# A change to a kernel

A Trainium2 kernel in Tile for eight cores. Each change is traced through the code before it is run; then its result is given, and at the end why.

## The inputs

From the reference program:

~~~python
D_MODEL = 2048
BATCH = 1
SEQ = 256
DEPTH = 1
CHUNK = 64
HEAD_DIM = 64
A_Q_HEADS = D_MODEL // 2 // HEAD_DIM
A_KV_HEADS = A_Q_HEADS // 8
A_GROUP = A_Q_HEADS // A_KV_HEADS
A_WINDOW = 128
A_WINDOW_CHUNKS = A_WINDOW // CHUNK
B_HEADS = D_MODEL // 2 // HEAD_DIM
B_LEFT_CHUNKS = 8
B_REL_CLIP = 256
T5_BUCKETS = 32
T5_MAX_DIST = 128
D_FF = -(-8 * D_MODEL // (3 * 256)) * 256
A_QW = A_Q_HEADS * HEAD_DIM
A_KVW = A_KV_HEADS * HEAD_DIM
B_W = B_HEADS * HEAD_DIM
IN_COLS = A_QW + 2 * A_KVW + 3 * B_W + 2 * D_MODEL
EPS = 1e-6
NEG = -1e30
kernel_name = 'hybrid_swa_sink_chunk_relbias_block'
_drawn_inputs = setup_float32
def setup_float32(seed: int = 0) -> dict:
    key = jax.random.key(0)
    ks = jax.random.split(key, 17)
    def nrm(k, shape, scale):
        return jax.random.normal(k, shape, jnp.float32) * scale
    return {
        'x': nrm(ks[0], (BATCH, SEQ, D_MODEL), 1.0),
        'norm_mix_g': 1.0 + nrm(ks[1], (DEPTH, D_MODEL), 0.02),
        'w_in': nrm(ks[2], (DEPTH, D_MODEL, IN_COLS), D_MODEL ** -0.5),
        'q_norm_a': 1.0 + nrm(ks[3], (DEPTH, HEAD_DIM), 0.02),
        'k_norm_a': 1.0 + nrm(ks[4], (DEPTH, HEAD_DIM), 0.02),
        'sink_a': nrm(ks[5], (DEPTH, A_Q_HEADS), 1.0),
        't5_bias': nrm(ks[6], (T5_BUCKETS, A_Q_HEADS), 0.3),
        'q_norm_b': 1.0 + nrm(ks[7], (DEPTH, HEAD_DIM), 0.02),
        'k_norm_b': 1.0 + nrm(ks[8], (DEPTH, HEAD_DIM), 0.02),
        'rel_bias_b': nrm(ks[9], (DEPTH, B_HEADS, 2 * B_REL_CLIP + 1), 0.3),
        'w_branch_a': nrm(ks[10], (DEPTH, A_QW, D_MODEL), A_QW ** -0.5),
        'w_branch_b': nrm(ks[11], (DEPTH, B_W, D_MODEL), B_W ** -0.5),
        'w_out': nrm(ks[12], (DEPTH, D_MODEL, D_MODEL), D_MODEL ** -0.5),
        'norm_ffn_g': 1.0 + nrm(ks[13], (DEPTH, D_MODEL), 0.02),
        'w_ffn_gate': nrm(ks[14], (DEPTH, D_MODEL, D_FF), D_MODEL ** -0.5),
        'w_ffn_up': nrm(ks[15], (DEPTH, D_MODEL, D_FF), D_MODEL ** -0.5),
        'w_ffn_down': nrm(ks[16], (DEPTH, D_FF, D_MODEL), D_FF ** -0.5),
    }
def setup_float32(seed=0):
    import zlib
    import numpy as np
    out = dict(_drawn_inputs(seed))
    spreads = {}
    factors = {'norm_mix_g': 8.0,
     'q_norm_a': 8.0,
     'k_norm_a': 8.0,
     'sink_a': 8.0,
     'q_norm_b': 8.0,
     'k_norm_b': 8.0,
     'norm_ffn_g': 3.788}
    for name, (base, spread) in spreads.items():
        noise = np.random.default_rng([zlib.crc32(name.encode()), seed]).standard_normal(out[name].shape)
        drawn = base * np.exp(spread * noise) if base else spread * noise
        out[name] = __import__('jax').numpy.asarray(drawn.astype(out[name].dtype))
    for name, factor in factors.items():
        out[name] = (out[name] * factor).astype(out[name].dtype)
    return out
def setup_inputs():
    return {k: jnp.asarray(v).astype(jnp.bfloat16) for k, v in setup_float32(0).items()}
~~~

## The kernel

This version passes the check below.

~~~python
import ml_dtypes
import numpy as np
import concourse.bass as bass
from concourse import mybir
AX = ("core_a", "core_b", "hbm")
BF = mybir.dt.bfloat16
F16 = mybir.dt.float16
F32 = mybir.dt.float32
I32 = mybir.dt.int32
ALU = mybir.AluOpType
ACT = mybir.ActivationFunctionType
XY = mybir.AxisListType
ET = mybir.EngineType
EPS = 1e-6
NEG = -1e30
def input_shard_spec():
    return {
        "w_branch_a": (None, None, AX),
        "w_branch_b": (None, None, AX),
        "w_out": (None, None, AX),
        "w_ffn_gate": (None, None, AX),
        "w_ffn_up": (None, None, AX),
        "w_ffn_down": (None, None, AX),
        "norm_ffn_g": (None, AX),
    }
def _bucket_onehot():
    rel = np.arange(-256, 128)
    nb, max_exact = 16, 8
    ret = (rel > 0).astype(np.int32) * nb
    n = np.abs(rel)
    large = max_exact + (
        np.log(np.maximum(n, 1) / max_exact) / np.log(128 / max_exact) * (nb - max_exact)
    ).astype(np.int32)
    large = np.minimum(large, nb - 1)
    b = ret + np.where(n < max_exact, n, large)
    return (b[None, :] == np.arange(32)[:, None]).astype(ml_dtypes.bfloat16)
def _masks():
    m = np.zeros((2, 128, 256), np.float32)
    m[0, :64, 192:] = NEG
    m[1, :64, 192:] = NEG
    m[1, :64, :64] = NEG
    m[1, 64:, :128] = NEG
    return m[:, ::-1].astype(ml_dtypes.bfloat16)
def kernel(tc, ins, outs):
    nc = tc.nc
    PE, DVE, AC, PL, SP = nc.tensor, nc.vector, nc.scalar, nc.gpsimd, nc.sync
    G = [list(range(8))]
    out = outs[0]
    eye = np.eye(128, dtype=np.float32)
    c_ident = nc.inline_tensor(
        np.concatenate([eye, eye[::-1]], 1).astype(ml_dtypes.bfloat16), name="c_ident"
    )
    c_onehot = nc.inline_tensor(_bucket_onehot(), name="c_onehot")
    c_masks = nc.inline_tensor(_masks(), name="c_masks")
    fl = np.zeros((8, 2), np.float32)
    fl[:4, 0] = 1.0
    fl[4:, 1] = 1.0
    c_flags = nc.inline_tensor(fl, name="c_flags")
    e_dram = nc.dram_tensor("e_dram", [4, 384], BF)
    def ids(e):
        pid = e.partition_id()
        a = pid // 4
        g = pid % 4
        return pid, a, g
    def within(v, lo, hi):
        return nc.s_assert_within(
            v, lo, hi,
            skip_runtime_bounds_check_because="one of the two terms is always zero: pid // 4 is 0 or 1",
        )
    sp_pid, sp_a, sp_g = ids(SP)
    offq = 1280 + sp_g * 256 - sp_a * 1280
    offk = (1 - sp_a) * (1280 + sp_g * 256) + 1024
    offv = (1 - sp_a) * (2304 + sp_g * 256) + 1024
    dv_pid, dv_a, dv_g = ids(DVE)
    pl_pid, pl_a, pl_g = ids(PL)
    win = ins["w_in"][0].rearrange("(k p) n -> p k n", p=128)
    x = ins["x"][0].rearrange("(t p) d -> p t d", p=128)
    sb = tc.sbuf_pool(name="sb", bufs=1)
    tmp = tc.sbuf_pool(name="tmp", bufs=2)
    ps = tc.psum_pool(name="ps", bufs=1)
    with sb as sb, tmp as tmp, ps as ps, tc.manual_schedule(engines={ET.PE, ET.SP, ET.DVE, ET.Activation}):
        def bank(tag="acc", dt=F32, shape=None, bufs=None):
            return ps.tile(
                shape or [128, 512], dt, tag=tag, name=tag,
                bufs=bufs or {"acc": 4, "tp": 2, "pd": 2}[tag],
            )
        oT_all = sb.tile([128, 8, 2, 256], BF, name="oT_all")
        mT_all = sb.tile([128, 2, 8, 2, 128], BF, name="mT_all")
        hT_all = sb.tile([128, 2, 8, 2, 128], BF, name="hT_all")
        ss_all = sb.tile([128, 8, 2], F32, name="ss_all")
        act_all = sb.tile([128, 5, 8, 256], BF, name="act_all")
        acth_all = sb.tile([128, 9, 256], BF, name="acth_all")
        out_all = sb.tile([128, 2, 8, 256], BF, name="out_all")
        shared = [oT_all, mT_all, hT_all, ss_all, act_all, acth_all, out_all]
        zt = sb.tile([128, 256], BF, name="zt")
        DVE.memset(zt[:], 0.0)
        wz = bank()
        for i in range(13):
            PE.matmul(wz[:, 0:256], zt[:, 0:128], zt[:], start=True, stop=True)
        onesb = sb.tile([128, 1], BF, name="onesb")
        DVE.memset(onesb[:], 1.0)
        warm = sb.tile([128, 1], F32, name="warm")
        DVE.memset(warm[:], 0.0)
        ident2 = sb.tile([128, 256], BF, name="ident2")
        AC.dma_start(out=ident2[:], in_=c_ident[:, :])
        ident = ident2[:, 0:128]
        flip = ident2[:, 128:256]
        par = sb.tile([16, 128], BF, name="par")
        AC.dma_start(out=par[:], in_=ins["norm_mix_g"][0].rearrange("(k p) -> k p", p=128))
        AC.activation(warm[:], warm[:], ACT.Exp)
        xs = sb.tile([128, 2, 2048], BF, name="xs", tag="xs")
        def load_x(j, o=0, n=512):
            cols = slice(j * 512 + o, j * 512 + o + n)
            SP.dma_start(out=xs[:, :, cols], in_=x[:, :, cols])
        load_x(0, 0, 256)
        load_x(0, 256, 256)
        load_x(1)
        wqkv = sb.tile([128, 3, 16, 256], BF, name="wqkv", tag="wqkv")
        def load_sec(s, off, k, n=4):
            return SP.dma_start(
                out=wqkv[:, s, k : k + n, :], in_=win[:, k : k + n, bass.ds(off, 256)]
            )
        load_sec(0, offk, 0)
        load_x(2)
        load_sec(0, offk, 4)
        load_x(3)
        load_sec(0, offk, 8)
        load_sec(0, offk, 12)
        for k in range(0, 16, 4):
            load_sec(1, offq, k)
        load_sec(2, offv, 0)
        load_sec(2, offv, 4)
        flags = sb.tile([128, 2], F32, name="flags")
        PL.dma_start(
            out=flags[:], in_=c_flags[bass.ds(pl_pid, 1), :].partition_broadcast(128)
        )
        t5s = sb.tile([32, 4], BF, name="t5s")
        PL.dma_start(out=t5s[:], in_=ins["t5_bias"][:, bass.ds(pl_g * 4, 4)])
        rbs = sb.tile([4, 384], BF, name="rbs")
        PL.dma_start(out=rbs[:], in_=ins["rel_bias_b"][0, bass.ds(pl_g * 4, 4), 0:384])
        oneh = sb.tile([32, 384], BF, name="oneh")
        PL.dma_start(out=oneh[:], in_=c_onehot[:, :])
        par2 = sb.tile([6, 128], BF, name="par2")
        for i, n in enumerate(("q_norm_a", "k_norm_a", "q_norm_b", "k_norm_b")):
            src = ins[n][0:1, :]
            dup = bass.AP(src.tensor, src.offset, [[64, 1], [0, 2], [1, 64]])
            PL.dma_start(
                out=par2[2 + i : 3 + i, :].rearrange("o (r d) -> o r d", r=2), in_=dup
            )
        PL.dma_start(out=par2[0:2, :], in_=ins["norm_ffn_g"][0].rearrange("(k p) -> k p", p=128))
        hds, kos, vos = [], [], []
        for j in range(4):
            hds.append(DVE.snap(within((1 - dv_a) * j + dv_a * (dv_g // 2), 0, 3)))
            kos.append(DVE.snap(within((1 - dv_a) * (64 * j) + dv_a * (dv_g // 2) * 64, 0, 192)))
            vos.append(
                PL.snap(within((1 - pl_a) * (64 * j) + pl_a * (128 + (pl_g // 2) * 64), 0, 192))
            )
        touch = sb.tile([128, 8], BF, name="touch")
        DVE.tensor_copy(touch[:], zt[:, bass.ds(kos[0], 8)])
        tp = bank("tp", BF, [128, 1024])
        PE.transpose(tp[:, 0:16], par[:, :], ident[0:16, 0:16])
        prm = sb.tile([128, 16], F32, name="prm")
        DVE.tensor_copy(prm[:], tp[:, 0:16])
        xT = sb.tile([128, 16, 256], F16, name="xT", tag="xT")
        ssx = sb.tile([128, 2, 4], F32, name="ssx")
        prmb = prm[:].rearrange("p (k o) -> p k o", o=1)
        def xgroup(q):
            tp = bank(("tp", "pd", "pd", "tp")[q % 4], BF, [128, 1024])
            for i in range(2):
                k = 2 * q + i
                for t in range(2):
                    PE.transpose(
                        tp[:, i * 256 + t * 128 : i * 256 + t * 128 + 128],
                        xs[:, t, k * 128 : (k + 1) * 128], ident,
                    )
            if q % 2 == 0:
                DVE.tensor_tensor(
                    xT[:, 2 * q : 2 * q + 2, :],
                    tp[:, 0:512].rearrange("p (k r) -> p k r", k=2),
                    prmb[:, 2 * q : 2 * q + 2, :].to_broadcast([128, 2, 256]), ALU.mult,
                )
            else:
                for i in range(2):
                    k = 2 * q + i
                    AC.activation(
                        xT[:, k, :], tp[:, i * 256 : (i + 1) * 256], ACT.Copy, scale=prm[:, k : k + 1]
                    )
        def rsqrt(dst, z, n):
            y = dst
            DVE.tensor_scalar(
                y.bitcast(I32), z.bitcast(I32), -0.5, float(0x5F3759DF), ALU.mult, ALU.add
            )
            for _ in range(2):
                a = tmp.tile([128, n], F32, name="nwt", tag="nwt%d" % n)
                DVE.tensor_mul(a[:], y, y)
                DVE.scalar_tensor_tensor(a[:], a[:], -0.5, z, ALU.mult, ALU.mult)
                DVE.scalar_tensor_tensor(y, a[:], 1.5, y, ALU.add, ALU.mult)
        def sect(s):
            p = bank()
            def part(k0, k1):
                for k in range(k0, k1):
                    for t in range(2):
                        PE.matmul(
                            p[:, t * 256 : (t + 1) * 256], xT[:, k, t * 128 : (t + 1) * 128],
                            wqkv[:, s, k, :], start=(k == 0 and t == 0), stop=(k == 15),
                            skip_group_check=True,
                        )
            return p, part
        def rnorm(p, z, r):
            sq = tmp.tile([128, 512], BF, name="sq")
            AC.activation(sq[:], p[:], ACT.Square)
            ssq = tmp.tile([128, 2, 4], F32, name="ssq")
            DVE.reduce_sum(ssq[:], sq[:].rearrange("p (t h d) -> p t h d", t=2, h=4), XY.X)
            DVE.scalar_tensor_tensor(
                z[:, 0:8].rearrange("p (t h) -> p t h", t=2), ssq[:], 1.0 / 64,
                epsx[:].rearrange("p (t o) -> p t o", o=1).to_broadcast([128, 2, 4]),
                ALU.mult, ALU.add,
            )
            rsqrt(r[:], z[:], z.shape[1])
            return r[:, 0:8].rearrange("p (t h) -> p t h", t=2)
        onesh = sb.tile([128, 128], BF, name="onesh")
        PL.memset(onesh[:], 1.0)
        def diag2(r, nm):
            hi = sb.tile([128, 2], BF, name="hi" + nm)
            lo = sb.tile([128, 2], F32, name="lo" + nm)
            hf = sb.tile([128, 2], F32, name="hf" + nm)
            DVE.tensor_copy(hi[:], r)
            DVE.tensor_copy(hf[:], hi[:])
            DVE.tensor_sub(lo[:], r, hf[:])
            d = sb.tile([128, 2, 2, 128], BF, name="dg" + nm)
            for t in range(2):
                AC.activation(d[:, t, 0, :], ident, ACT.Copy, scale=hf[:, t : t + 1])
                AC.activation(d[:, t, 1, :], ident, ACT.Copy, scale=lo[:, t : t + 1])
            return d
        def row_bcast(p, d):
            for t in range(2):
                for i in range(2):
                    PE.matmul(
                        p[:, t * 128 : (t + 1) * 128], onesh[:], d[:, t, i, :],
                        start=(i == 0), stop=(i == 1),
                    )
        def transposed(src, nm):
            tp = bank("tp", F16, [128, 1024])
            for c in range(2):
                for t in range(2):
                    PE.transpose(
                        tp[:, c * 256 + t * 128 : c * 256 + (t + 1) * 128],
                        src[:, t, c * 128 : (c + 1) * 128], identh[:],
                    )
            o = sb.tile([128, 2, 256], F16, name=nm)
            v = tp[:, 0:512].rearrange("p (c r) -> p c r", c=2)
            return o, v
        def square(j):
            for t in range(2):
                junk = tmp.tile([128, 512], BF, name="junk", tag="junk%d" % t)
                xj = xs[:, t, j * 512 : (j + 1) * 512]
                if t == 0:
                    AC.activation(junk[:], xj, ACT.Square, accum_out=ssx[:, t, j : j + 1])
                else:
                    DVE.scalar_tensor_tensor(
                        junk[:], xj, 1.0, xj, ALU.mult, ALU.mult, accum_out=ssx[:, t, j : j + 1]
                    )
        pk, kpart = sect(0)
        for q in range(4):
            xgroup(q)
        kpart(0, 4)
        square(0)
        xgroup(4)
        xgroup(5)
        square(1)
        kpart(4, 8)
        xgroup(6)
        xgroup(7)
        kpart(8, 12)
        t5f = sb.tile([32, 4], BF, name="t5f")
        PL.tensor_scalar(t5f[:], t5s[:], flags[0:32, 1:2], None, ALU.mult)
        selb = sb.tile([4, 4], BF, name="selb")
        PL.tensor_scalar(selb[:], ident[0:4, 0:4], flags[0:4, 0:1], None, ALU.mult)
        ep = bank()
        PE.matmul(ep[0:4, 0:384], t5f[:], oneh[:], start=True, stop=False)
        PE.matmul(ep[0:4, 0:384], selb[:], rbs[:], start=False, stop=True)
        es = sb.tile([4, 384], BF, name="es")
        square(2)
        AC.copy(es[:], ep[0:4, 0:384])
        square(3)
        SP.dma_start(out=e_dram[:, :], in_=es[:])
        maskt = sb.tile([128, 256], BF, name="maskt")
        SP.dma_start(
            out=maskt[:],
            in_=c_masks[bass.ds(sp_a, 1), :, :].rearrange("o p c -> (o p) c"),
        )
        sinkb = sb.tile([128, 4], BF, name="sinkb")
        SP.dma_start(
            out=sinkb[:], in_=ins["sink_a"][0:1, bass.ds(sp_g * 4, 4)].partition_broadcast(128)
        )
        load_sec(2, offv, 8)
        load_sec(2, offv, 12)
        ub = sb.tile([128, 4, 257], BF, name="ub")
        SP.dma_start(
            out=ub[:, :, 0:256], in_=bass.AP(e_dram, 1, [[1, 128], [384, 4], [1, 256]])
        )
        wg = sb.tile([128, 2, 16, 256], BF, name="wg", tag="wg")
        for s in range(2):
            off = 4352 + 2048 * s + sp_pid * 256
            for k in range(0, 16, 8):
                SP.dma_start(out=wg[:, s, k : k + 8, :], in_=win[:, k : k + 8, bass.ds(off, 256)])
        xres = sb.tile([128, 2, 256], BF, name="xres")
        SP.dma_start(out=xres[:], in_=x[:, :, bass.ds(sp_pid * 256, 256)])
        wbr = sb.tile([128, 16, 256], BF, name="wbr")
        for i, n in enumerate(("w_branch_b", "w_branch_a")):
            SP.dma_start(
                out=wbr[:, i * 8 : i * 8 + 8, :],
                in_=ins[n][0].rearrange("(k p) n -> p k n", p=128),
            )
        kpart(12, 16)
        identh = sb.tile([128, 128], F16, name="identh")
        PL.tensor_copy(identh[:], ident)
        msx = sb.tile([128, 2], F32, name="msx")
        DVE.reduce_sum(msx[:], ssx[:], XY.X)
        zk = sb.tile([128, 10], F32, name="zk")
        rk10 = sb.tile([128, 10], F32, name="rk10")
        zx, rx = zk[:, 8:10], rk10[:, 8:10]
        DVE.tensor_scalar(zx, msx[:], 1.0 / 2048, EPS, ALU.mult, ALU.add)
        epsx = sb.tile([128, 2], F32, name="epsx")
        DVE.tensor_scalar(epsx[:], zx, EPS, None, ALU.mult)
        twoI = sb.tile([128, 128], BF, name="twoI")
        PL.tensor_scalar(twoI[:], ident, 2.0, None, ALU.mult)
        negb = sb.tile([128, 1], F32, name="negb")
        PL.tensor_scalar(negb[:], flags[:, 0:1], NEG, None, ALU.mult)
        PL.tensor_scalar(
            ub[:, :, 256:257].rearrange("p j o -> p (j o)"), sinkb[:], flags[:, 1:2], negb[:, 0:1],
            ALU.mult, ALU.add,
        )
        for j in range(4):
            PL.tensor_tensor(ub[:, j, 0:256], ub[:, j, 0:256], maskt[:], ALU.add)
        pq, qpart = sect(1)
        qpart(0, 4)
        tp = bank("tp", BF, [128, 1024])
        PE.transpose(tp[:, 0:6], par2[:, :], ident[0:6, 0:6])
        rk = rnorm(pk, zk, rk10)
        prm2 = sb.tile([128, 6], F32, name="prm2")
        DVE.tensor_copy(prm2[:], tp[:, 0:6])
        gq = sb.tile([128, 4], F32, name="gq")
        PL.tensor_scalar(gq[:, 0:1], prm2[:, 2:3], 0.125, prm2[:, 3:4], ALU.mult, ALU.mult)
        PL.tensor_scalar(gq[:, 1:2], prm2[:, 4:5], 0.125, prm2[:, 5:6], ALU.mult, ALU.mult)
        PL.tensor_tensor(gq[:, 2:3], gq[:, 0:1], flags[:, 1:2], ALU.mult)
        PL.tensor_scalar(
            gq[:, 3:4], gq[:, 1:2], flags[:, 0:1], gq[:, 2:3], ALU.mult, ALU.add
        )
        gf = sb.tile([128, 2], F32, name="gf")
        PL.tensor_scalar(gf[:], prm2[:, 0:2], 0.5, None, ALU.mult)
        ksel = sb.tile([128, 2, 4, 64], F16, name="ksel")
        pkv = pk[:].rearrange("p (t n) -> p t n", t=2)
        for j in range(4):
            DVE.tensor_tensor(
                ksel[:, :, j, :], pkv[:, :, bass.ds(kos[j], 64)],
                rk[:, :, bass.ds(hds[j], 1)].to_broadcast([128, 2, 64]), ALU.mult,
            )
        qpart(4, 16)
        pv, vpart = sect(2)
        vpart(0, 2)
        kT, kTp = transposed(ksel[:].rearrange("p t h d -> p t (h d)"), "kT")
        zq = sb.tile([128, 8], F32, name="zq")
        rq8 = sb.tile([128, 8], F32, name="rq8")
        rnorm(pq, zq, rq8)
        AC.copy(kT[:], kTp)
        qn = sb.tile([128, 8, 64], F16, name="qn")
        DVE.tensor_tensor(
            qn[:], pq[:].rearrange("p (a d) -> p a d", d=64),
            rq8[:].rearrange("p (h o) -> p h o", o=1).to_broadcast([128, 8, 64]), ALU.mult,
        )
        dgx = diag2(rx, "x")
        vpart(2, 16)
        qT_fin = transposed(qn[:].rearrange("p (t h) d -> p t (h d)", t=2), "qT")
        psS = []
        for j in range(4):
            p = bank("acc" if j < 2 else "pd")
            PE.matmul(p[:, 0:129], flip, ub[:, j, 128:257], start=True, stop=False, skip_group_check=True)
            PE.matmul(p[:, 129:386], flip, ub[:, j, :], start=False, stop=False, skip_group_check=True)
            psS.append(p)
        qT, qTp = qT_fin
        DVE.tensor_scalar(qT[:], qTp, gq[:, 3:4], None, ALU.mult)
        for j in range(4):
            p = psS[j]
            b0, c = (j % 2) * 64, j // 2
            q_, k_ = qT[b0 : b0 + 64, c, :], kT[b0 : b0 + 64, c, :]
            PE.matmul(p[:, 0:128], q_[:, 0:128], k_[:, 0:128], start=False, stop=True, skip_group_check=True)
            PE.matmul(p[:, 129:385], q_[:, 128:256], k_, start=False, stop=True, skip_group_check=True)
        P, ls = [], []
        vn = sb.tile([128, 2, 256], BF, name="vn")
        for t in range(2):
            AC.activation(
                vn[:, t, :], pv[:, t * 256 : (t + 1) * 256], ACT.Copy, scale=rx[:, t : t + 1]
            )
        vsel = sb.tile([128, 2, 4, 64], BF, name="vsel")
        for j in range(4):
            PL.tensor_copy(vsel[:, :, j, :], vn[:, :, bass.ds(vos[j], 64)])
        def soft1(j):
            p = psS[j]
            nm = tmp.tile([128, 2], F32, name="nm", bufs=4)
            DVE.reduce_max(nm[:, 1:2], p[:, 129:386], XY.X, negate=True)
            DVE.reduce_max(nm[:, 0:1], p[:, 0:129], XY.X, negate=True)
            pt = sb.tile([128, 386], BF, name="P%d" % j)
            l = tmp.tile([128, 2], F32, name="l", bufs=4)
            AC.activation(pt[:, 0:129], p[:, 0:129], ACT.Exp, bias=nm[:, 0:1], accum_out=l[:, 0:1])
            AC.activation(pt[:, 129:386], p[:, 129:386], ACT.Exp, bias=nm[:, 1:2], accum_out=l[:, 1:2])
            P.append(pt)
            ls.append(l)
        def soft2(j):
            pt, l = P[j], ls[j]
            ri = tmp.tile([128, 2], F32, name="ri", bufs=4)
            DVE.reciprocal(ri[:], l[:])
            DVE.tensor_scalar(pt[:, 0:128], pt[:, 0:128], ri[:, 0:1], None, ALU.mult)
            DVE.tensor_scalar(pt[:, 129:385], pt[:, 129:385], ri[:, 1:2], None, ALU.mult)
        th = sb.tile([128, 2, 2, 2, 128], F32, name="th", tag="th")
        Rx = sb.tile([128, 256], F32, name="Rx")
        def gates(r):
            p = bank()
            def part(n0, n1):
                for n in range(n0, n1):
                    g, k = n // 16, n % 16
                    s_, m = g // 2, g % 2
                    PE.matmul(
                        p[:, g * 128 : (g + 1) * 128], wg[:, s_, k, m * 128 : (m + 1) * 128],
                        xT[:, k, r * 128 : (r + 1) * 128], start=(k == 0), stop=(k == 15),
                    )
            def fin():
                v = th[:, r].rearrange("p s m r -> p (s m) r")
                DVE.tensor_tensor(
                    v, p[:].rearrange("p (g r) -> p g r", g=4),
                    Rx[:, r * 128 : (r + 1) * 128].rearrange("p (o r) -> p o r", o=1).to_broadcast([128, 4, 128]),
                    ALU.mult,
                )
                AC.activation(v, v, ACT.Tanh, scale=0.5)
            return part, fin
        PT = []
        def ptrans(j):
            tp = bank("tp", BF, [128, 1024])
            for i, o in enumerate((0, 129, 257)):
                PE.transpose(tp[:, i * 128 : (i + 1) * 128], P[j][:, o : o + 128], ident)
            o = sb.tile([128, 384], BF, name="PT%d" % j)
            AC.copy(o[:], tp[:, 0:384])
            PT.append(o)
        oT = sb.tile([128, 2, 256], BF, name="oT")
        def attnv(c):
            po = bank("pd")
            for jj in range(2):
                j = 2 * c + jj
                o_ = po[jj * 64 : jj * 64 + 64, :]
                PE.matmul(o_[:, 0:128], vsel[:, 0, j, :], PT[j][:, 0:128], start=True, stop=True)
                PE.matmul(o_[:, 128:256], vsel[:, 0, j, :], PT[j][:, 128:256], start=True, stop=False)
                PE.matmul(o_[:, 128:256], vsel[:, 1, j, :], PT[j][:, 256:384], start=False, stop=True)
            return DVE.tensor_copy(oT[:, c, :], po[:, 0:256])
        cc_cm = tc.collective(
            replica_groups=G, shared_outs=[t[:] for t in shared], sems=20
        )
        with cc_cm as cc:
            nsem = [0]
            def bcast(dst, src, pat):
                s = cc.sems[nsem[0]]
                nsem[0] += 1
                n = cc.remote_dma_broadcast_einops(dst, src, remote_sem=s, repeat=pat)
                cc.wait_inc(s, n, acquire=[dst])
            for j in range(4):
                soft1(j)
            g0, f0 = gates(0)
            g1, f1 = gates(1)
            g0(0, 32)
            pr = bank()
            row_bcast(pr, dgx)
            AC.copy(Rx[:], pr[:, 0:256])
            soft2(0)
            soft2(1)
            g0(32, 42)
            ptrans(0)
            g0(42, 50)
            soft2(2)
            ptrans(1)
            g0(50, 60)
            soft2(3)
            ptrans(2)
            attnv(0)
            bcast(oT_all[:, :, 0, :], oT[:, 0, :], "R p r -> S p R r")
            ptrans(3)
            g0(60, 64)
            o_done = attnv(1)
            bcast(oT_all[:, :, 1, :], oT[:, 1, :], "R p r -> S p R r")
            f0()
            g1(0, 18)
            def after(dma, inst):
                tc.add_manual_dep(
                    dma.ins, inst.ins.name,
                    mybir.DependencyInfo(mybir.DependencyClass.Sync, mybir.DependencyReason.DATA),
                    reason="exchange goes into the DMA queues before the later weights",
                )
            wo = sb.tile([128, 16, 256], BF, name="wo", tag="xs")
            wor = ins["w_out"][0].rearrange("(k p) n -> p k n", p=128)
            gr = ins["w_ffn_gate"][0].rearrange("(k p) n -> p k n", p=128)
            ur = ins["w_ffn_up"][0].rearrange("(k p) n -> p k n", p=128)
            wgt0 = sb.tile([128, 16, 256], BF, name="wgt0")
            wmid = sb.tile([128, 16, 768], BF, name="wmid")
            wup1 = sb.tile([128, 16, 384], BF, name="wup1", tag="wg")
            def load_wo(k):
                return SP.dma_start(out=wo[:, k : k + 4, :], in_=wor[:, k : k + 4, :])
            def load_wgt0(k):
                return SP.dma_start(out=wgt0[:, k : k + 4, :], in_=gr[:, k : k + 4, 0:256])
            def load_gb(k, n=2):
                return SP.dma_start(out=wmid[:, k : k + n, 320:768], in_=gr[:, k : k + n, 256:704])
            load_wo(0)
            load_wo(4)
            after(load_wo(8), o_done)
            load_wo(12)
            load_wgt0(0)
            mT = sb.tile([128, 2, 2, 128], BF, name="mT")
            pba = [None, None]
            def br(r, which, lo, c, first, last):
                p = pba[r][which]
                for m in range(2):
                    for i in range(4):
                        PE.matmul(
                            p[:, m * 128 : (m + 1) * 128],
                            wbr[:, (lo + i) * 2 + c, m * 128 : (m + 1) * 128],
                            oT_all[:, lo + i, c, r * 128 : (r + 1) * 128],
                            start=(first and m == 0 and i == 0), stop=(last and i == 3),
                            skip_group_check=True,
                        )
            def merge(r):
                pb, pa = pba[r]
                tb = tmp.tile([128, 2, 128], F32, name="tb")
                ta = tmp.tile([128, 2, 128], F32, name="ta")
                va, vb = [q[:, 0:256].rearrange("p (m r) -> p m r", m=2) for q in (pa, pb)]
                DVE.scalar_tensor_tensor(tb[:], th[:, r, 1], 1.0, vb, ALU.add, ALU.mult)
                DVE.scalar_tensor_tensor(ta[:], th[:, r, 0], 1.0, va, ALU.add, ALU.mult)
                d = DVE.tensor_add(mT[:, r], ta[:], tb[:])
                bcast(mT_all[:, r], mT[:, r], "R p m r -> S p R m r")
                return d
            pba[0] = (bank(), bank())
            br(0, 0, 0, 0, True, False)
            br(0, 1, 4, 0, True, False)
            g1(18, 24)
            br(0, 0, 0, 1, False, True)
            br(0, 1, 4, 1, False, True)
            m_done = merge(0)
            after(load_wgt0(4), m_done)
            load_wgt0(8)
            load_wgt0(12)
            load_gb(0)
            g1(24, 64)
            f1()
            pba[1] = (bank(), bank())
            br(1, 0, 0, 0, True, False)
            br(1, 0, 0, 1, False, True)
            br(1, 1, 4, 0, True, False)
            br(1, 1, 4, 1, False, True)
            m_done = merge(1)
            after(load_gb(2), m_done)
            hg = sb.tile([128, 2, 2, 128], BF, name="hg")
            hhi = sb.tile([128, 2, 2, 128], BF, name="hhi")
            hlo = sb.tile([128, 2, 2, 128], BF, name="hlo")
            sqh = sb.tile([128, 2, 2, 128], BF, name="sqh")
            ph = [bank("tp", F32, [128, 512]), bank("tp", F32, [128, 512])]
            pds = [bank("pd"), bank("pd")]
            def resid(r):
                for m in range(2):
                    for i, h_ in enumerate((hhi, hlo)):
                        PE.matmul(
                            pds[r][:, m * 128 : (m + 1) * 128], h_[:, r, m, :], ident,
                            start=(i == 0 and m == 0), stop=False, skip_group_check=True,
                        )
            gfb = gf[:].rearrange("p (m o) -> p m o", o=1).to_broadcast([128, 2, 128])
            pss = None
            for r in range(2):
                for m in range(2):
                    PE.matmul(
                        ph[r][:, m * 128 : (m + 1) * 128], xres[:, r, m * 128 : (m + 1) * 128], twoI[:],
                        start=(m == 0), stop=False, skip_group_check=True,
                    )
            for r in range(2):
                for c in range(8):
                    for half in range(2):
                        for m in range(2):
                            PE.matmul(
                                ph[r][:, m * 128 : (m + 1) * 128],
                                wo[:, c * 2 + half, m * 128 : (m + 1) * 128],
                                mT_all[:, r, c, half, :], start=False, stop=(half == 1 and c == 7),
                                skip_group_check=True,
                            )
                v = ph[r][:, 0:256].rearrange("p (m r) -> p m r", m=2)
                h_done = DVE.tensor_tensor(hg[:, r], v, gfb, ALU.mult)
                bcast(hT_all[:, r], hg[:, r], "R p m r -> S p R m r")
                AC.activation(sqh[:, r], v, ACT.Square, scale=0.5)
                AC.copy(hhi[:, r], v)
                DVE.tensor_sub(hlo[:, r], v, hhi[:, r])
                if r == 0:
                    after(load_gb(4), h_done)
                    load_gb(6)
                else:
                    after(load_gb(8), h_done)
                    load_gb(10)
            resid(0)
            load_gb(12, 4)
            for k in range(0, 16, 4):
                SP.dma_start(out=wmid[:, k : k + 4, 0:320], in_=ur[:, k : k + 4, 0:320])
            for k in range(0, 16, 4):
                SP.dma_start(out=wup1[:, k : k + 4, :], in_=ur[:, k : k + 4, 320:704])
            wd = sb.tile([128, 44, 256], BF, name="wd", tag="wqkv")
            wdf = ins["w_ffn_down"][0].rearrange("(c r) n -> c r n", r=704)
            def load_wd(i):
                r0 = i * 128 if i < 2 else i * 128 + 64
                return SP.dma_start(
                    out=wd[:, i * 8 : i * 8 + 8, :],
                    in_=wdf[:, r0 : r0 + 128].rearrange("c p n -> p c n"),
                )
            def load_wdh():
                for par_ in range(2):
                    SP.dma_start(
                        out=wd[par_ * 64 : par_ * 64 + 64, 40:44, :],
                        in_=ins["w_ffn_down"][0].rearrange("(s q r) n -> q r s n", q=2, r=704)[
                            par_, 256:320
                        ],
                    )
            def proj(jobs, order, r=None, between=None):
                for g, grp in enumerate(order):
                    for p, w, c0, lead in jobs:
                        for i, k in enumerate(grp):
                            first = g == 0 and i == 0
                            last = g == len(order) - 1 and i == len(grp) - 1
                            if r is None:
                                o_, h_ = p, hT_all[:, :, k // 2, k % 2, :]
                            else:
                                o_, h_ = p[:, r * 128 : (r + 1) * 128], hT_all[:, r, k // 2, k % 2, :]
                            PE.matmul(
                                o_, w[:, k, c0 : c0 + 128], h_,
                                start=(first and lead and r != 1), stop=last, skip_group_check=True,
                            )
                    if g == 2 and between is not None:
                        between()
            by_chunk = [list(range(q, q + 4)) for q in range(0, 16, 4)]
            whole = [list(range(16))]
            def silu_a(p, nm, lo=0):
                a, t_ = pgs[:, nm, :], tg[:, nm, :]
                DVE.tensor_tensor(a[lo:], p[lo:], Rh[lo:], ALU.mult)
                AC.activation(t_[lo:], a[lo:], ACT.Tanh, scale=0.5)
                PL.tensor_tensor(a[lo:], a[lo:], Rh[lo:], ALU.mult)
            def silu_b(nm, lo=0):
                a, t_ = pgs[:, nm, :], tg[:, nm, :]
                DVE.scalar_tensor_tensor(t_[lo:], t_[lo:], 1.0, a[lo:], ALU.add, ALU.mult)
                return t_
            pgs = sb.tile([128, 6, 256], F32, name="pgs", tag="xT")
            tg = sb.tile([128, 6, 256], F32, name="tg", tag="th")
            def finish_act(m, a, pu_):
                at = sb.tile([128, 256], BF, name="act%d" % m)
                d = DVE.tensor_tensor(at[:], pu_, a, ALU.mult)
                bcast(act_all[:, m, :, :], at[:], "R p r -> S p R r")
                return d
            def pair(tag):
                b_ = bank(tag, F32, [128, 512])
                return b_[:, 0:256], b_[:, 256:512]
            pg0, pg1 = pair("acc")
            first2 = [(pg0, wgt0, 0, True), (pg1, wgt0, 128, False)]
            proj(first2, by_chunk, 0)
            resid(1)
            pss = bank()
            for t in range(2):
                for m in range(2):
                    PE.matmul(
                        pss[:, t : t + 1], sqh[:, t, m, :], onesb[:, 0:1],
                        start=(m == 0), stop=(m == 1),
                    )
            ssl = sb.tile([128, 2], F32, name="ssl")
            s_done = DVE.tensor_copy(ssl[:], pss[:, 0:2])
            bcast(ss_all[:], ssl[:], "R p t -> S p R t")
            zh = sb.tile([128, 2], F32, name="zh")
            ssh = sb.tile([128, 2], F32, name="ssh")
            DVE.reduce_sum(ssh[:], ss_all[:].rearrange("p r t -> p t r"), XY.X)
            DVE.tensor_scalar(zh[:], ssh[:], 1.0 / 2048, EPS, ALU.mult, ALU.add)
            rh = sb.tile([128, 2], F32, name="rh")
            rsqrt(rh[:], zh[:], 2)
            Rh = sb.tile([128, 256], F32, name="Rh")
            dgh = diag2(rh[:], "h")
            proj(first2, by_chunk, 1)
            def row_scale():
                prh = bank()
                row_bcast(prh, dgh)
                DVE.tensor_copy(Rh[:], prh[:, 0:256])
            pg2, pg3 = pair("acc")
            pg4, _ = pair("acc")
            proj(
                [(pg2, wmid, 384, True), (pg3, wmid, 512, False), (pg4, wmid, 640, True)],
                by_chunk, None, row_scale,
            )
            for n, p in enumerate((pg0, pg1, pg2, pg3, pg4)):
                silu_a(p, n)
            a0, a1, a2, a3, a4 = [silu_b(n) for n in range(5)]
            pu0, pu1 = pair("tp")
            px, _ = pair("tp")
            proj([(pu0, wmid, 0, True), (pu1, wmid, 128, False), (px, wmid, 256, True)], by_chunk)
            silu_a(px, 5, 64)
            load_wd(0)
            load_wd(1)
            load_wdh()
            load_wd(2)
            load_wd(3)
            finish_act(0, a0, pu0)
            finish_act(1, a1, pu1)
            ax = silu_b(5, 64)
            ath = sb.tile([64, 256], BF, name="acth")
            DVE.tensor_tensor(ath[:], px[0:64], ax[64:128], ALU.mult)
            bcast(acth_all[0:64, 1:9, :], ath[:], "R p r -> S p R r")
            bcast(acth_all[64:128, 0:8, :], ath[:], "R p r -> S p R r")
            for m, a in ((2, a2), (3, a3), (4, a4)):
                pu_, _ = pair("acc")
                proj([(pu_, wup1, (m - 2) * 128, True)], whole)
                d = finish_act(m, a, pu_)
                if m == 2:
                    after(load_wd(4), d)
            def down(t, parts, last=False):
                ra = slice(t * 128, (t + 1) * 128)
                seq = []
                for i in parts:
                    if i == "h":
                        seq += [(acth_all[:, 1 + 2 * s, ra], 40 + s) for s in range(4)]
                    else:
                        seq += [(act_all[:, i, c, ra], i * 8 + c) for c in range(8)]
                for n, (l_, w_) in enumerate(seq):
                    PE.matmul(
                        pds[t][:, 0:256], l_, wd[:, w_, :], start=False,
                        stop=(last and n == len(seq) - 1), skip_group_check=True,
                    )
            def finish_out(t):
                ot = sb.tile([128, 256], BF, name="ot%d" % t)
                AC.activation(ot[:], pds[t][:, 0:256], ACT.Copy, scale=0.5)
                step = 128 if t == 0 else 32
                for r0 in range(0, 128, step):
                    rr = slice(r0, r0 + step)
                    bcast(out_all[rr, t, :, :], ot[rr, :], "R p n -> S p R n")
                for r0 in range(0, 128, 32):
                    rr = slice(r0, r0 + 32)
                    (AC if t == 1 and (r0 // 32) % 2 else SP).dma_start(
                        out=out[0, t * 128 + r0 : t * 128 + r0 + 32, :],
                        in_=out_all[rr, t, :, :].rearrange("p r n -> p (r n)"),
                    )
            down(0, (0, 1, "h"))
            down(1, (0, 1))
            down(0, (2, 3, 4), True)
            finish_out(0)
            down(1, ("h", 2, 3, 4), True)
            finish_out(1)
~~~

## The check

Each version is built for the chip and then run in the instruction-level simulator with its race detector on. The run must end, and the outputs must be finite and agree with the reference within bounds. A version can fail by a data race, a semaphore race, a deadlock, NaN or inf, wrong values, a read of memory that it has not written, or a refusal by the build. The simulator fills memory that was never written with NaN and refuses most reads of bytes that still belong to an earlier tile. Tile gives a tile its slot at its first write; tiles of one tag take their slots in the order in which the code first writes them, while other ready work may be reordered; a deadlock over slots is found when the kernel is built.

## Change 1, to the kernel above

~~~diff
--- before.py
+++ after.py
@@ -102,19 +102,19 @@
         warm = sb.tile([128, 1], F32, name="warm")
         DVE.memset(warm[:], 0.0)
         ident2 = sb.tile([128, 256], BF, name="ident2")
+        xs = sb.tile([128, 2, 2048], BF, name="xs", tag="xs")
+        def load_x(j, e=SP):
+            e.dma_start(
+                out=xs[:, :, j * 512 : (j + 1) * 512], in_=x[:, :, j * 512 : (j + 1) * 512]
+            )
+        load_x(0, AC)
         AC.dma_start(out=ident2[:], in_=c_ident[:, :])
         ident = ident2[:, 0:128]
         flip = ident2[:, 128:256]
         par = sb.tile([16, 128], BF, name="par")
         AC.dma_start(out=par[:], in_=ins["norm_mix_g"][0].rearrange("(k p) -> k p", p=128))
+        load_x(1, AC)
         AC.activation(warm[:], warm[:], ACT.Exp)
-        xs = sb.tile([128, 2, 2048], BF, name="xs", tag="xs")
-        def load_x(j, o=0, n=512):
-            cols = slice(j * 512 + o, j * 512 + o + n)
-            SP.dma_start(out=xs[:, :, cols], in_=x[:, :, cols])
-        load_x(0, 0, 256)
-        load_x(0, 256, 256)
-        load_x(1)
         wqkv = sb.tile([128, 3, 16, 256], BF, name="wqkv", tag="wqkv")
         def load_sec(s, off, k, n=4):
             return SP.dma_start(
@@ -186,15 +186,7 @@
                         xT[:, k, :], tp[:, i * 256 : (i + 1) * 256], ACT.Copy, scale=prm[:, k : k + 1]
                     )
         def rsqrt(dst, z, n):
-            y = dst
-            DVE.tensor_scalar(
-                y.bitcast(I32), z.bitcast(I32), -0.5, float(0x5F3759DF), ALU.mult, ALU.add
-            )
-            for _ in range(2):
-                a = tmp.tile([128, n], F32, name="nwt", tag="nwt%d" % n)
-                DVE.tensor_mul(a[:], y, y)
-                DVE.scalar_tensor_tensor(a[:], a[:], -0.5, z, ALU.mult, ALU.mult)
-                DVE.scalar_tensor_tensor(y, a[:], 1.5, y, ALU.add, ALU.mult)
+            PL.tensor_scalar(dst, z, -0.5, None, ALU.pow)
         def sect(s):
             p = bank()
             def part(k0, k1):
@@ -370,7 +362,7 @@
             rq8[:].rearrange("p (h o) -> p h o", o=1).to_broadcast([128, 8, 64]), ALU.mult,
         )
         dgx = diag2(rx, "x")
-        vpart(2, 16)
+        vpart(2, 9)
         qT_fin = transposed(qn[:].rearrange("p (t h) d -> p t (h d)", t=2), "qT")
         psS = []
         for j in range(4):
@@ -386,6 +378,7 @@
             q_, k_ = qT[b0 : b0 + 64, c, :], kT[b0 : b0 + 64, c, :]
             PE.matmul(p[:, 0:128], q_[:, 0:128], k_[:, 0:128], start=False, stop=True, skip_group_check=True)
             PE.matmul(p[:, 129:385], q_[:, 128:256], k_, start=False, stop=True, skip_group_check=True)
+        vpart(9, 16)
         P, ls = [], []
         vn = sb.tile([128, 2, 256], BF, name="vn")
         for t in range(2):
~~~

### Trace

1. Hunks in order.
 a. `xs` is declared earlier, and `load_x` becomes `load_x(j, e=SP)` with one 512-column DMA per call. Pieces 0 and 1 go to the AC queue around `ident2` and `par`; three SP calls go.
 b. `rsqrt` loses its DVE seed and Newton steps (tmp tags `nwt10`, `nwt8`, `nwt2`) and becomes one `PL.tensor_scalar(dst, z, -0.5, None, ALU.pow)`. It touches `rk10`/`zk`, `rq8`/`zq` and `rh`/`zh`.
 c. `vpart(2, 16)` becomes `vpart(2, 9)`: the `pv` bank, `xT`, `wqkv` section 2.
 d. `vpart(9, 16)` is added after the q·k matmuls and before `vn` reads `pv`.

2. Coverage of `xs`. `load_x(0, AC)` writes columns 0:512 and `load_x(1, AC)` writes 512:1024. The untouched calls `load_x(2)` and `load_x(3)` use the default `e=SP` and write 1024:1536 and 1536:2048. All 2048 columns are written, for both t. The first reader is `xgroup(0)`, which transposes `xs[:, t, 0:128]`; the middle one, `xgroup(4)`, reads from column 1024; `xgroup(7)` reads up to 2048. `square(j)` reads column block j. The old signature's `o` and `n` have no other caller.

3. Is the queue change legal and ordered? The transfer is plain and has no cast, HBM to SBUF over 128 partitions, and the Trainium skill's DMA page gives such transfers to SP or ACT as HWDGE. The same page warns that DMAs on one queue do not complete in order. The readers do not rely on queue order: Tile gives each read of `xs` a wait on the DMA that wrote it, and the pieces are disjoint. Nothing on AC before these DMAs waits on PE or DVE except `AC.activation(warm...)`, which waits only for `DVE.memset(warm[:], 0.0)` and comes after both. No stall cycle arises.

4. Slot of tag `xs`. The first tile is now written by the AC DMA. The later tile of that tag is `wo`, first written by `load_wo(0)` well after the last `xgroup` and `square` reads in code order. Moving the declaration up does not reorder the two, so with one slot `wo` still waits for the same readers.

5. Operands of the new `rsqrt`. `zk` is F32 [128, 10] and `rk10` F32 [128, 10]; `zq` and `rq8` are [128, 8]; `zh` and `rh` are [128, 2]. All six are SBUF, so the rule that GpSimd cannot touch PSUM is met. Shapes agree at each call, and -0.5 is an immediate with no second operation. Whether GpSimd carries `pow` is a point on which the Trainium skill does not say; no printed line forbids it, and the kernel already runs other `PL.tensor_scalar` arithmetic on F32 tiles.

6. Are all bytes of `z` written before the power reads them? For `zk`, columns 8:10 come from `DVE.tensor_scalar(zx, msx[:], 1.0 / 2048, EPS, ...)` and columns 0:8 from the `scalar_tensor_tensor` in `rnorm`; both precede the call. For `zq` all 8 columns come from that same line, and `epsx` is written before either call. For `zh` both columns come from `DVE.tensor_scalar(zh[:], ssh[:], ...)`. Nothing unwritten is read.

7. Can the power give NaN or inf? `zx` is a mean square plus 1e-6, so it is positive. The `rnorm` value is a mean of squares plus 1e-6 times `zx`, also positive. `zh` is a sum of squares over 2048 plus 1e-6. A positive base to -0.5 is finite at these sizes. The removed code converged to z to the power -1/2: its step is y·(1.5 − 0.5·z·y²). The value is the same within the iteration's error.

8. Ordering across engines. DVE now writes `z`, PL writes `r`, and DVE reads `rk10` in `ksel`, `diag2` and `rq8` in `qn`. These were same-queue edges and are now cross-engine edges. The tiles come from `sb.tile`, so Tile emits those waits. The dynamic read `rk[:, :, bass.ds(hds[j], 1)]` is still an access to `rk10`, bounded by `within(..., 0, 3)`. Partitions are the same on both sides, so the GpSimd warning about cores reading each other's partitions does not apply.

9. Could PL block behind work that waits for `rsqrt`? Code before the first call puts the `ub` mask additions on PL. They wait for the `ub` DMA, which waits for `e_dram`, `es`, `AC.copy(es...)` and the `ep` matmuls. On PE `ep` comes before `kpart(12, 16)`; on AC the copy follows `square(2)`. None of these reads `rk10`, `rq8` or `rh`. PL is absent from the `manual_schedule` set, so its ready work may move, but that chain has no edge back from `rsqrt` in either order.

10. The late call inside the collective. `rsqrt(rh[:], zh[:], 2)` on PL needs `ss_all` from every core, and each core's `ss_all` broadcast needs only `ssl`, made from `sqh`. No core's broadcast of `ss_all` or of the earlier `hT_all` reads `rh`. The consumers, `diag2` and then `Rh`, come later, and `silu_a` already has PL wait on `Rh` with `PL.tensor_tensor(a[lo:], a[lo:], Rh[lo:], ALU.mult)`. PL therefore already waited on this exchange transitively. How the broadcasts are queued is not printed, but the dependencies are acyclic across cores.

11. The split of `vpart`. `vpart(0, 2)` does k = 0 and 1, `vpart(2, 9)` k = 2 to 8, `vpart(9, 16)` k = 9 to 15. That is 16 values of k, once each, with two t per k: 32 matmuls. `start` is true only at k = 0, t = 0; `stop` falls at k = 15. Does a `start=True` in between clear `pv`'s bits? The flip matmuls with `start=True` go to `psS` tiles in two `acc` and two `pd` slots. The skill's PSUM page confines a clear to the bank written, and `pv` holds its own bank. Its partial sums survive.

12. PSUM slots. First writes of `acc` run `wz`, `pk`, `ep`, `pq`, `pv`, `psS[0]`, `psS[1]`, `g0`'s bank, `pr`; the split does not alter this, since `pv` is first written in `vpart(0, 2)`. With four slots, `pv` can take that of `wz`. `psS[0]` and `psS[1]` take those of `pk` (last read by `ksel`) and `ep` (last read by the `es` copy). `g0` takes that of `pq`, after `qn`. `pr` takes that of `pv`, after `vn`, and `vn` waits for `vpart(9, 16)`, which PE issues before `g0(0, 32)`. No PE matmul waits on a release that needs a later PE matmul.

13. Does PE stall for ever before `vpart(9, 16)`? The q·k matmuls need `qT` (DVE from `qTp` and `gq`) and `kT` (AC copy). On AC, `kT` precedes `dgx` and the `vn` copies, so AC does not wait on `pv` before it delivers `kT`. On DVE, `qT` comes before `soft1`, and its inputs `gq` and `qTp` do not read `pv`. The `ub` inputs were already required before the q·k matmuls. The chain closes.

14. Readers of `pv` and reuse of `wqkv`. Both `vn` activations follow `vpart(9, 16)` in the code and read the finished sums. `wd`, with tag `wqkv`, is first written by `load_wd(0)` far later and waits for the last section 2 matmul. SBUF use only shrinks, because the `nwt` tags vanish.

15. Weighing. No fault follows from the printed lines. The riskiest new access is PL's write of `rk10` and `rq8` between two DVE uses, closed by Tile's tracking of the `sb.tile` accesses and by the fully written, positive `z`. Acceptance of `pow` on GpSimd is the residual doubt, and a refusal by the build would be the first way to fail. The forecast is a pass.

Verdict before the run: it passes the check (chance of passing: 87 in 100).

### Result

The version was refused by the build.

~~~text
AssertionError: tensor_scalar on nc.gpsimd: op0=pow and op1=bypass must each be one of bypass, add, subtract, mult, max, min, is_equal, is_gt, is_ge, is_le, is_lt, the Pool engine's TENSOR_SCALAR op set (neuron-cc: NCC_IXCG966 "Instruction engine check failed (Pool)"; a bit-vector op pair is a Vector-engine-only form there, NCC_IBIR766). not_equal and the bit-vector ops run on nc.vector.tensor_scalar; divide, pow, mod and abs_max on neither engine's tensor_scalar
~~~

## Trying a fix

The message names op0=pow and op1=bypass: `ALU.pow` and the absent second operation of `PL.tensor_scalar(dst, z, -0.5, None, ALU.pow)` in `rsqrt`, added by change 1. Pool's listed set has bypass, add, subtract, mult and comparisons, but no pow, so the build stops at its first call, the one for `pk`; the calls for `pq` and `zh` share the line. Steps 5 and 15 held this only as a doubt. The message also denies pow to `nc.vector.tensor_scalar`, so moving the line cannot help. The repair must supply z to the power -1/2 from mult and add. The integer-view seed returns to DVE in its original, passing form, and both Newton steps stay on Pool in operation forms the kernel already uses there. No other printed line uses pow.

~~~diff
--- before.py
+++ after.py
@@ -187,5 +187,14 @@
                     )
         def rsqrt(dst, z, n):
-            PL.tensor_scalar(dst, z, -0.5, None, ALU.pow)
+            y = dst
+            DVE.tensor_scalar(
+                y.bitcast(I32), z.bitcast(I32), -0.5, float(0x5F3759DF), ALU.mult, ALU.add
+            )
+            for _ in range(2):
+                a = tmp.tile([128, n], F32, name="nwt", tag="nwt%d" % n)
+                PL.tensor_tensor(a[:], y, y, ALU.mult)
+                PL.tensor_tensor(a[:], a[:], z, ALU.mult)
+                PL.tensor_scalar(a[:], a[:], -0.5, 1.5, ALU.mult, ALU.add)
+                PL.tensor_tensor(y, y, a[:], ALU.mult)
         def sect(s):
             p = bank()
~~~

Only mult and add remain on Pool. Each step still forms y·(1.5 − 0.5·z·y²), from the passing kernel's seed. Each `nwt` tag has two tiles for two slots, in the original space. DVE writes the seed, Pool refines it and DVE reads it; Tile orders those accesses, and `prm2` needs no Pool result from Newton. The remaining risk is a fault in the AC loads or the split `vpart` that the build refusal hid, and it looks small. Chance of passing: 90 in 100.

The patched version passed the check.

The run confirms that `rsqrt` without `ALU.pow` builds and passes; the patched version was not run on a chip. The patch cures the fault and gives up an all-Pool `rsqrt`: the seed is on DVE again, and the `nwt` tags return. Newton on DVE was another place. "forms the kernel already uses there" is too wide: no earlier Pool `tensor_scalar` takes two immediates. "must supply z to the power -1/2 from mult and add" is too strict: a ScalarE `Sqrt` followed by a VectorE reciprocal was another way, though no run here tries it. The AC loads and split `vpart` were not tested alone.

## Why change 1 failed

The deciding rule comes from the build's assertion: each operation of a Pool `tensor_scalar` must be in the engine's set for that instruction form. The message makes no exception for the dtype, shape or memory of the operands. Before the change `rsqrt` built its value on DVE from `ALU.mult` and `ALU.add`, and every Pool `tensor_scalar` in the kernel kept to those two operations. That the call in `rnorm(pk, zk, rk10)` raised the refusal is likely, as it comes first in the code.

On a chip. The build refuses this version, so no program exists and nothing reaches a chip.

The trace in hindsight. Step 5 went wrong. It asked whether GpSimd carries `pow`, wrote that "no printed line forbids it", and leaned on the kernel's "other `PL.tensor_scalar` arithmetic". That arithmetic proves only its own operations: every `PL.tensor_scalar` in the kernel before the change uses `ALU.mult`, alone or with `ALU.mult` or `ALU.add`. No line of that kernel uses `pow` on any engine, and the replaced code reached its value with a bitcast seed and two Newton rounds on DVE. Those two facts should have weighed far more against the operation. They make a refusal plausible, not certain: the full operation set is first printed in the message, though someone who knows the Pool rule could name it before the run.

Step 15 did name the right failure mode, as "residual doubt", but 87 in 100 left it too little weight. Steps 6 and 8, on the written bytes of `z` and the edges between DVE and Pool, still apply to the patched version, which passed with both engines writing the result tile.

To carry over. When a computation moves to a GpSimd `tensor_scalar`, check each ALU operation, not just operand memory and dtype, against that engine's set for that instruction form; `mult` and `add` there say nothing of `pow`.
